# A change to a kernel

A Trainium2 kernel in Tile for eight cores. Each change is traced through the code before it is run; then its result is given, and at the end why.

## The inputs

From the reference program:

~~~python
D_MODEL = 1024
BATCH = 1
SEQ = 512
DEPTH = 2
GRID_W = 64
CTX_LEN = 256
HEAD_DIM = 64
NA_HEADS = 8
NA_WIDTH = NA_HEADS * HEAD_DIM
WIN_R = 8
WIN_C = 16
GQA_Q_HEADS = 8
GQA_KV_HEADS = 2
GQA_GROUP = GQA_Q_HEADS // GQA_KV_HEADS
GQA_WIDTH = GQA_Q_HEADS * HEAD_DIM
GQA_KV_WIDTH = GQA_KV_HEADS * HEAD_DIM
Q_BLOCK = 128
ROPE_THETA = 10000.0
ROT_AXIS = HEAD_DIM // 2
EPS = 1e-6
SPLIT_SIZES = (NA_WIDTH, NA_WIDTH, GQA_KV_WIDTH, GQA_KV_WIDTH,
               NA_WIDTH, GQA_WIDTH, NA_WIDTH, GQA_WIDTH, D_MODEL, D_MODEL)
KV_COLS = 2 * NA_WIDTH + 2 * GQA_KV_WIDTH
IN_COLS = sum(SPLIT_SIZES)
kernel_name = "hybrid_na_gqa_prefix_dit"
_drawn_inputs = setup_float32
def setup_float32(seed: int = 0) -> dict:
    key = jax.random.key(0)
    ks = jax.random.split(key, 16)
    f32 = jnp.float32
    nrm = lambda k, shape, s: jax.random.normal(k, shape, f32) * s
    return {
        "x": nrm(ks[0], (BATCH, SEQ, D_MODEL), 1.0),
        "c": nrm(ks[1], (BATCH, D_MODEL), 1.0),
        "ctx": nrm(ks[2], (BATCH, CTX_LEN, D_MODEL), 1.0),
        "c_ctx": nrm(ks[3], (D_MODEL,), 1.0),
        "w_ada": nrm(ks[4], (DEPTH, D_MODEL, 3 * D_MODEL), D_MODEL ** -0.5),
        "b_ada": nrm(ks[5], (DEPTH, 3 * D_MODEL), 0.02),
        "norm_g": 1.0 + nrm(ks[6], (DEPTH, D_MODEL), 0.05),
        "w_in": nrm(ks[7], (DEPTH, D_MODEL, IN_COLS), D_MODEL ** -0.5),
        "q_norm_a": 1.0 + nrm(ks[8], (DEPTH, HEAD_DIM), 0.05),
        "k_norm_a": 1.0 + nrm(ks[9], (DEPTH, HEAD_DIM), 0.05),
        "q_norm_b": 1.0 + nrm(ks[10], (DEPTH, HEAD_DIM), 0.05),
        "k_norm_b": 1.0 + nrm(ks[11], (DEPTH, HEAD_DIM), 0.05),
        "rpb": nrm(ks[12], (DEPTH, NA_HEADS, 2 * WIN_R - 1, 2 * WIN_C - 1), 0.1),
        "w_o_a": nrm(ks[13], (DEPTH, NA_WIDTH, D_MODEL), NA_WIDTH ** -0.5),
        "w_o_b": nrm(ks[14], (DEPTH, GQA_WIDTH, D_MODEL), GQA_WIDTH ** -0.5),
        "w_out": nrm(ks[15], (DEPTH, D_MODEL, D_MODEL), D_MODEL ** -0.5),
    }
def setup_float32(seed=0):
    import zlib
    import numpy as np
    out = dict(_drawn_inputs(seed))
    spreads = {}
    factors = {'b_ada': 3.645,
     'norm_g': 3.98,
     'q_norm_a': 8.0,
     'k_norm_a': 8.0,
     'q_norm_b': 8.0,
     'k_norm_b': 8.0,
     'rpb': 8.0}
    for name, (base, spread) in spreads.items():
        noise = np.random.default_rng([zlib.crc32(name.encode()), seed]).standard_normal(out[name].shape)
        drawn = base * np.exp(spread * noise) if base else spread * noise
        out[name] = __import__('jax').numpy.asarray(drawn.astype(out[name].dtype))
    for name, factor in factors.items():
        out[name] = (out[name] * factor).astype(out[name].dtype)
    return out
def setup_inputs():
    return {k: jnp.asarray(v).astype(jnp.bfloat16) for k, v in setup_float32(0).items()}
~~~

## The kernel

This version passes the check below.

~~~python
import numpy as np
import ml_dtypes
import concourse.tile as tile
import concourse.bass as bass
from concourse import mybir
AF = mybir.ActivationFunctionType
OP = mybir.AluOpType
AX = mybir.AxisListType
BF, F32, F32R, F16 = mybir.dt.bfloat16, mybir.dt.float32, mybir.dt.float32r, mybir.dt.float16
ALL = ("core_a", "core_b", "hbm")
G = [list(range(8))]
SL = [(0, 3), (1, 5), (3, 7), (5, 8)]
XL = [(0, 4), (0, 6), (2, 8), (4, 8)]
XO = [0, 4, 10, 16]
NEG = -1e30
LO, HI, FULL = slice(0, 64), slice(64, 128), slice(0, 128)
def input_shard_spec():
    return {
        "ctx": (None, ALL, None),
        "w_ada": (None, None, ALL),
        "b_ada": (None, ALL),
        "rpb": (None, ALL, None, None),
    }
def _tables():
    cst = np.zeros((128, 512), np.float32)
    cst[:, 0:128] = np.eye(128)
    cst[:, 128:256] = 1.0 / 1024
    cst[0:64, 256:320] = 1.0 / 64
    cst[64:128, 320:384] = 1.0 / 64
    cst[0:64, 384:448] = np.eye(64)
    for h in range(2):
        for a in range(2):
            for j in range(16):
                cst[64 + a * 32 + h * 16 + j, 384 + 64 + h * 32 + a * 16 + j] = 1.0
    cst = cst.astype(ml_dtypes.bfloat16)
    inv = 1.0 / (10000.0 ** (np.arange(16, dtype=np.float32) / 16))
    rope = np.ones((64, 2, 72), np.float32)
    for a, sl in enumerate((slice(0, 8), slice(8, 72))):
        ang = np.arange(sl.stop - sl.start, dtype=np.float32)[None] * inv[:, None].astype(np.float32)
        for h in range(2):
            s = slice(h * 32 + a * 16, h * 32 + a * 16 + 16)
            rope[s, 0, sl] = np.cos(ang)
            rope[s, 1, sl] = np.sin(ang) if h == 0 else -np.sin(ang)
    p = np.arange(128)
    kc0 = (p // 64) * 8 + p % 8
    mask = np.full((128, 20, 8), NEG, np.float32)
    for kt in range(4):
        for s in range(*XL[kt]):
            qc = s * 8 + np.arange(8)
            cs = np.clip(qc - 8, 0, 48)
            kc = 16 * kt + kc0
            ok = (kc[:, None] >= cs[None]) & (kc[:, None] < cs[None] + 16)
            mask[:, XO[kt] + s - XL[kt][0], :] = np.where(ok, 0.0, NEG)
    return cst, rope, mask.reshape(128, 160).astype(ml_dtypes.bfloat16)
def kernel(tc, ins, outs):
    nc = tc.nc
    v, sc, gp, pe = nc.vector, nc.scalar, nc.gpsimd, nc.tensor
    out = outs[0]
    x, c, ctx, c_ctx = ins["x"], ins["c"], ins["ctx"], ins["c_ctx"]
    w_ada, b_ada, norm_g, w_in = ins["w_ada"], ins["b_ada"], ins["norm_g"], ins["w_in"]
    pid = nc.partition_id()
    cst_np, rope_np, mask_np = _tables()
    cst_d = nc.inline_tensor(cst_np, name="cst_d")
    rope_d = nc.inline_tensor(rope_np, name="rope_d")
    mask_d = nc.inline_tensor(mask_np, name="mask_d")
    zero_d = nc.inline_tensor(np.zeros((2, 512), ml_dtypes.bfloat16), name="zero_d")
    rscr = nc.dram_tensor("rscr", (2, 512), BF, kind="Internal")
    escr = nc.dram_tensor("escr", (2, 16, 15, 32), BF, kind="Internal")
    with tc.sbuf_pool(name="sb", bufs=1) as sb, tc.psum_pool(name="ps", bufs=1) as psp, \
            tc.manual_schedule():
        sc.preload_act_table_set("natural_log_exp_and_others")
        PS = psp.tile([128, 4096], F32, name="PS")
        def B(i):
            return PS[:, 512 * i:512 * i + 512]
        def T(shape, dt, name):
            return sb.tile(shape, dt, name=name)
        cv2 = T([128, 2, 8], BF, "cv2")
        wada = T([128, 2, 8, 384], BF, "wada")
        wsrc = w_ada.rearrange("l (p k) c -> l p k c", p=128)
        cst = T([128, 512], BF, "cst")
        rows = T([32, 128], BF, "rows")
        rows2 = T([4, 128], BF, "rows2")
        xn = T([64, 1024], BF, "xn")
        cn = T([32, 1024], BF, "cn")
        nc.sync.dma_start(out=cv2[:, 0, :], in_=c[0, :].rearrange("(p k) -> p k", p=128))
        nc.scalar.dma_start(out=cv2[:, 1, :], in_=c_ctx[:].rearrange("(p k) -> p k", p=128))
        nc.sync.dma_start(out=wada[:, 0, 0:4], in_=wsrc[0, :, 0:4])
        nc.sync.dma_start(out=wada[:, 0, 4:8], in_=wsrc[0, :, 4:8])
        warm_ = T([128, 512], F16, "pt0")
        v.memset(warm_[:], 0.0)
        v.memset(rows[:], 0.0)
        nc.scalar.dma_start(out=cst[:], in_=cst_d[:, :])
        nc.scalar.dma_start(out=rows[16:22, :], in_=b_ada[:, :].flatten().rearrange("(r p) -> r p", p=128))
        nc.scalar.dma_start(out=rows[0:16, :], in_=norm_g[:, :].flatten().rearrange("(r p) -> r p", p=128))
        nc.sync.dma_start(out=xn[:], in_=x[0].rearrange("(r c) d -> r c d", c=64)[:, bass.ds(pid * 8, 8), :])
        WC = {n: T([128, 8, w], BF, "WC" + n) for n, w in (("k", 128), ("q", 128), ("v", 128), ("z", 128), ("g", 256))}
        WF = {n: T([128, 8, w], F32R, "WF" + n) for n, w in (("k", 128), ("q", 128), ("v", 128), ("z", 128), ("g", 256))}
        WO = T([128, 8, 1024], BF, "WO")
        WOUT = T([128, 8, 1024], BF, "WOUT")
        COLS = {"k": [(0, 1, 64), (1024, 4, 64)], "q": [(1280, 1, 64), (1792, 1, 64)],
                "v": [(512, 1, 64), (1152, 4, 64)], "z": [(2304, 1, 64), (2816, 1, 64)],
                "g": [(3328, 1, 128), (4352, 1, 128)]}
        def load_win(l, names):
            for nm in names:
                for i, (base, div, n) in enumerate(COLS[nm]):
                    off = (pid // div if div > 1 else pid) * n + base
                    nc.sync.dma_start(out=WC[nm][:, :, i * n:i * n + n],
                                      in_=w_in[l, :, bass.ds(off, n)].rearrange("(k p) c -> p k c", p=128))
        def conv(nm, e):
            if nm in "kq":
                e.tensor_copy(WF[nm][:, :, 0:64], WC[nm][:, :, 0:64])
                for h in range(2):
                    e.tensor_copy(WF[nm][:, :, 64 + 32 * h:96 + 32 * h].rearrange("p k (a j) -> p k a j", a=2),
                                  WC[nm][:, :, 64:128].rearrange("p k (a h j) -> p k h a j", a=2, h=2)[:, :, h])
            else:
                e.tensor_copy(WF[nm][:], WC[nm][:])
        def load_wo(l):
            for i in range(2):
                hs = slice(4 * i, 4 * i + 4)
                nc.sync.dma_start(out=WO[0:64, hs], in_=ins["w_o_a"][l].rearrange("(h p) c -> p h c", p=64)[:, hs])
                nc.sync.dma_start(out=WO[64:128, hs], in_=ins["w_o_b"][l].rearrange("(h p) c -> p h c", p=64)[:, hs])
        def load_wout(l):
            for i in range(4):
                hs = slice(2 * i, 2 * i + 2)
                nc.sync.dma_start(out=WOUT[:, hs], in_=ins["w_out"][l].rearrange("(k p) c -> p k c", p=128)[:, hs])
        nc.sync.dma_start(out=cn[:], in_=ctx[0])
        for r0, nm in ((0, "q_norm_"), (2, "k_norm_")):
            for i in range(2):
                nc.sync.dma_start(out=rows2[r0:r0 + 2, 64 * i:64 * i + 64], in_=ins[nm + "ab"[i]][:, :])
        load_win(0, "kq")
        mask = T([128, 20, 8], BF, "mask")
        TB = [T([128, 8, 32], BF, f"TB{l}") for l in range(2)]
        def load_tb(l):
            for g2 in range(2):
                nc.sync.dma_start(out=TB[l][g2 * 64:g2 * 64 + 64].rearrange("p a b -> p (a b)"),
                                  in_=bass.AP(escr, (l * 16 + g2 * 8) * 480, [[32, 8], [480, 8], [1, 256]]))
        cf = T([128, 128], F32R, "cf")
        eps = T([128, 1], F32, "eps")
        vec = T([128, 32], F32, "vec")
        qkv = T([128, 4], F32, "qkv")
        rope = T([128, 2, 72], F32, "rope")
        rg = T([128, 2, 2, 8], F32, "rg")
        XT = T([128, 8, 96], F32, "XT")
        XG = T([128, 8, 96], F32, "XG")
        c35 = T([128, 1], F32, "c35")
        QA, KA, QB, KB = (T([128, 768], F32R, n) for n in ("QA", "KA", "QB", "KB"))
        VA = T([128, 6, 128], F16, "VA")
        VB = T([128, 6, 128], F16, "VB")
        BIAS = T([128, 20, 8, 8], BF, "BIAS")
        MOD = [T([128, 8, 6], F32, f"MOD{l}") for l in range(2)]
        HF = [T([128, 8 * n, 8], F32R, f"HF{n}") for n in (64, 32)]
        AT = [T([128, 8, 96], F16, f"AT{l}") for l in range(2)]
        TG = [T([128, 8, 2, 96], F16, f"TG{l}") for l in range(2)]
        OUT_ = T([128, 8, 512], BF, "OUT")
        OUT = [OUT_[64 * i:64 * i + 64] for i in range(2)]
        hv = [HF[q][:].rearrange("p (R t) b -> p R t b", R=8) for q in range(2)]
        ident, on1024, bd64 = cst[:, 0:128], cst[:, 128:256], cf[:]
        zt = T([128, 768], F32, "zt")
        rt = T([128, 2, 2, 512], F32, "rt")
        sq = T([128, 8, 96], BF, "sq")
        rs = T([128, 96], F32, "rs")
        ht = zt[:].rearrange("p (b t) -> p b t", b=8)
        hf = [T([128, n, 8], F32R, f"hf{n}") for n in (64, 32)]
        sqk = [T([128, 512], F32R, f"sqk{i}") for i in range(2)]
        rq = [T([128, 512], F32, f"rq{i}") for i in range(2)]
        pt = [warm_] + [T([128, 512], F16, f"pt{i}") for i in range(1, 6)]
        mm_ = T([128, 4], F32, "mm_")
        ma, mb, mc = (T([128, 4], BF, n) for n in ("ma", "mb", "mc"))
        mbc = T([128, 4], BF, "mbc")
        vt = T([128, 768], F16, "vt")
        sz = T([128, 768], F32, "sz")
        lnd = T([128, 768], F32, "lnd")
        t2 = [lnd[:, 0:512], zt[:, 0:512]]
        att = T([128, 768], F16, "att")
        tg = [T([128, 8, 2, n], F16, f"tg{n}") for n in (64, 32)]
        sg = [T([128, 512], F32, f"sg{i}") for i in range(2)]
        t1 = [t[:] for t in sg]
        m1 = [T([128, 4, 96], F16, f"m1{i}") for i in range(2)]
        m2 = [T([128, 4, 96], F16, f"m2{i}") for i in range(2)]
        mg = T([128, 8, 96], F16, "mg")
        xf = T([128, 8, 64], BF, "xf")
        xo = sq[:].rearrange("p b t -> p (b t)")[:, 0:512]
        nc.gpsimd.dma_start(out=rscr[:, 8:473], in_=ins["rpb"][:, 0].rearrange("l a b -> l (a b)"))
        nc.gpsimd.dma_start(out=rscr[:, 0:8], in_=zero_d[:, 0:8])
        nc.gpsimd.dma_start(out=rscr[:, 473:512], in_=zero_d[:, 0:39])
        gp.memset(VA[:], 1.0)
        gp.memset(VB[:], 1.0)
        v.memset(sz[:], 0.0)
        v.memset(lnd[:], 1.0)
        for e, t, q in ((v, QA, HI), (v, QB, LO), (gp, KA, HI), (gp, KB, LO)):
            e.tensor_copy(t[q, :], sz[q, :])
        gp.memset(BIAS[:], NEG)
        cs_ = T([128, 2, 8], F32, "cs_")
        ce = T([128, 2, 8], F32, "ce")
        chl = T([128, 4, 8], F16, "chl")
        v.memset(eps[:], 1e-6)
        v.memset(c35[:], 35.0)
        v.tensor_scalar(cs_[:], cv2[:], -1.0, 80.0, op0=OP.mult, op1=OP.min)
        sc.activation(ce[:], cs_[:], AF.Exp)
        sc.activation(KA[64:65, :], lnd[64:65, :], AF.Copy)
        sc.activation(KB[0:1, :], lnd[0:1, :], AF.Copy)
        v.tensor_scalar(ce[:], ce[:], 1.0, None, op0=OP.add)
        v.reciprocal(ce[:], ce[:])
        v.tensor_tensor(out=cs_[:], in0=cv2[:], in1=ce[:], op=OP.mult)
        v.tensor_copy(chl[:, 0:2], cs_[:])
        v.tensor_tensor(out=chl[:, 2:4], in0=cs_[:], in1=chl[:, 0:2], op=OP.subtract)
        v.tensor_copy(cf[:], cst[:, 256:384])
        def warm(n, lhsT, rhs):
            w = B(3)
            for i in range(n):
                pe.matmul(w[:, 0:rhs.free_size()], lhsT=lhsT, rhs=rhs, start=True, stop=True)
        warm(11, warm_[:, 0:128], warm_[:])
        shared = [t[:] for t in MOD + HF + AT + TG + [OUT_]]
        with tc.collective(replica_groups=G, shared_outs=shared, sems=20) as cc:
            sems = iter(cc.sems)
            def bcast(dst, src, **kw):
                s = next(sems)
                inc = cc.remote_dma_broadcast_einops(dst, src, remote_sem=s, **kw)
                cc.wait_inc(s, inc, acquire=[dst])
            mods = {}
            def mod_part(l):
                mp = B(1)[:, 0:12].rearrange("p (b q) -> p b q", b=3)
                for b in range(3):
                    for k in range(8):
                        pe.matmul(mp[:, b], lhsT=wada[:, l, k, b * 128:b * 128 + 128], rhs=chl[:, :, k],
                                  start=(k == 0), stop=(k == 7))
                mm = T([128, 3, 4], F32, f"mm{l}")
                my = T([128, 3, 2], F32, f"my{l}")
                v.tensor_copy(mm[:], mp)
                v.tensor_tensor(out=my[:], in0=mm[:, :, 0:2], in1=mm[:, :, 2:4], op=OP.add)
                v.tensor_tensor(out=my[:], in0=my[:], in1=vec[:, 16 + 3 * l:19 + 3 * l].unsqueeze(2).to_broadcast([128, 3, 2]), op=OP.add)
                bcast(MOD[l][:], my[:].rearrange("p a b -> p (a b)"), repeat="R p f -> S p R f")
            def mod_use(l):
                md = MOD[l][:].rearrange("p r (b q) -> p (r b) q", q=2)
                gs = T([128, 8, 2], F32, f"gs{l}")
                v.scalar_tensor_tensor(gs[:], md[:, 8:16], 1.0, vec[:, 8 * l:8 * l + 8].unsqueeze(2).to_broadcast([128, 8, 2]), op0=OP.add, op1=OP.mult)
                gth = T([128, 8, 2], F32, f"gth{l}")
                v.tensor_scalar(gth[:], md[:, 16:24], 0.5, None, op0=OP.mult)
                mods[l] = (md[:, 0:8], gs, gth)
            vps = B(4)
            pe.matmul(vps[:, 0:32], lhsT=rows[:], rhs=ident[0:32, 0:32], start=True, stop=True)
            v.tensor_copy(vec[:], vps[:, 0:32])
            mod_part(0)
            for l in range(2):
                nc.sync.dma_start(out=escr[l], in_=bass.AP(rscr, l * 512, [[1, 16], [31, 15], [1, 32]]))
            load_win(0, "v")
            load_win(0, "z")
            nc.sync.dma_start(out=mask[:], in_=mask_d[:, :].rearrange("p (s c) -> p s c", c=8))
            load_tb(0)
            nc.sync.dma_start(out=rope[64:128], in_=rope_d[:, :, :])
            qb_ = T([128, 4], BF, "qb_")
            xps = PS[:, 2048:3072].rearrange("p (b t) -> p b t", b=8)
            for b in range(8):
                pe.matmul(xps[:, b, 0:64], lhsT=xn[:, b * 128:b * 128 + 128], rhs=ident[0:64, 0:64], start=True, stop=True)
            for b in range(8):
                pe.matmul(xps[:, b, 64:96], lhsT=cn[:, b * 128:b * 128 + 128], rhs=ident[0:32, 0:32], start=True, stop=True)
            for a, b in ((slice(0, 4), slice(4, 8)), (slice(4, 8), slice(0, 4))):
                sc.activation(sq[:, a], xps[:, a, 0:96], AF.Square)
                v.tensor_copy(XT[:, b], xps[:, b, 0:96])
            def make_qkv():
                pr = B(6)
                pe.matmul(pr[:, 0:4], lhsT=rows2[:], rhs=ident[0:4, 0:4], start=True, stop=True)
                v.tensor_copy(qb_[:], pr[:, 0:4])
                pr2 = B(7)
                pe.matmul(pr2[:, 0:4], lhsT=cst[:, 384:512], rhs=qb_[:], start=True, stop=True)
                v.tensor_scalar(qkv[:, 0:2], pr2[:, 0:2], 0.125, None, op0=OP.mult)
                v.tensor_copy(qkv[:, 2:4], pr2[:, 2:4])
            def scale_x(l, bs, q, e=v):
                s, n = (slice(64, 96), 32) if q else (slice(0, 64), 64)
                gs = mods[l][1]
                e.tensor_tensor(out=XG[:, bs, s], in0=XT[:, bs, s], in1=gs[:, bs, q:q + 1].to_broadcast([128, bs.stop - bs.start, n]), op=OP.mult)
            def norm_h(l):
                ms = B(1)
                for k in range(8):
                    pe.matmul(ms[:, 0:96], lhsT=on1024, rhs=sq[:, k], start=(k == 0), stop=(k == 7))
                sc.activation(rs[:], ms[:, 0:96], AF.Ln, bias=eps[:])
                sc.activation(rs[:], rs[:], AF.Exp, scale=-0.5)
                bc = lambda t, q, n: t[:, :, q:q + 1].to_broadcast([128, 8, n])
                if l == 0:
                    mod_use(0)
                    scale_x(0, slice(0, 8), 1)
                    scale_x(0, slice(0, 8), 0, gp)
                sh = mods[l][0]
                for q, t0, s in ((1, 0, slice(64, 96)), (0, 0, slice(0, 32)), (0, 32, slice(32, 64))):
                    d = hf[q][:, t0:t0 + 32].rearrange("p t b -> p b t")
                    v.tensor_tensor(out=ht[:, :, s], in0=XG[:, :, s], in1=rs[:, s].unsqueeze(1).to_broadcast([128, 8, 32]), op=OP.mult)
                    v.tensor_tensor(out=d, in0=ht[:, :, s], in1=bc(sh, q, 32), op=OP.add)
                bcast(hv[1].rearrange("p R t b -> p R (t b)"), hf[1][:].rearrange("p t b -> p (t b)"), repeat="R p f -> S p R f")
                for i in range(2):
                    ts = slice(32 * i, 32 * i + 32)
                    bcast(hv[0][:, :, ts].rearrange("p R t b -> p R (t b)"), hf[0][:, ts].rearrange("p t b -> p (t b)"), repeat="R p f -> S p R f")
                warm(20 if l else 14, on1024, sq[:].rearrange("p b t -> p (b t)")[:, 0:512])
            def bias_tables(l):
                for kt in range(4):
                    s0, s1 = SL[kt]
                    o = XO[kt] + s0 - XL[kt][0]
                    n = s1 - s0
                    hi = 32 - (s0 - (2 * kt - 1)) * 8
                    src = TB[l][:, ::-1, hi - 8 * n:hi][:, :, ::-1].rearrange("p r (s c) -> p s r c", c=8)
                    gp.tensor_tensor(out=BIAS[:, o:o + n], in0=src,
                                     in1=mask[:, o:o + n].unsqueeze(2).to_broadcast([128, n, 8, 8]), op=OP.add)
            for l in range(2):
                cq = l == 0
                xc = lambda t: t[:, 0:512].rearrange("p (R t) -> p R t", R=8)
                if l == 0:
                    conv("k", gp)
                    conv("q", gp)
                    norm_h(0)
                    conv("v", gp)
                    bias_tables(0)
                    conv("z", gp)
                    make_qkv()
                    sc.activation(WC["g"][0:1, 0, 0:1], HF[1][0:1, 0, 0:1].bitcast(F32), AF.Copy)
                    load_win(0, "g")
                    nc.sync.dma_start(out=wada[:, 1], in_=wsrc[1])
                    load_wo(0)
                    load_win(1, "kqvz")
                    load_wout(0)
                    load_tb(1)
                for j, gi in ((0, 2 + l), (1, l)):
                    v.tensor_scalar(rg[HI, j], rope[HI, :, 0:8], qkv[HI, gi:gi + 1], None, op0=OP.mult)
                    for a in range(2):
                        for i in range(2):
                            rr = rg[HI, j, a, 4 * i:4 * i + 4].unsqueeze(1).unsqueeze(3).to_broadcast([64, 8, 4, 8])
                            cc_ = rope[HI, a, 8:72].rearrange("p (s c) -> p s c", s=8).unsqueeze(2).to_broadcast([64, 8, 4, 8])
                            v.tensor_tensor(out=rt[HI, a, j, 256 * i:256 * i + 256].rearrange("p (s r c) -> p s r c", s=8, r=4),
                                            in0=rr, in1=cc_, op=OP.mult)
                def px(dst, nm, rhs, off=0):
                    for k in range(8):
                        pe.matmul(dst, lhsT=WF[nm][:, k, off:off + 128], rhs=rhs(k), start=(k == 0), stop=(k == 7))
                rc = lambda k: HF[1][:, :, k]
                rx = lambda i: (lambda k: hv[0][:, :, 32 * i:32 * i + 32, k])
                rfull = lambda k: HF[0][:, :, k]
                xi = lambda t, i: t.rearrange("p (R t) -> p R t", R=8)
                def kq(ps, rhs, q):
                    px(ps[:, 0:256], "k", rhs)
                    if q:
                        px(ps[:, 256:512], "q", rhs)
                def sumsq(n, i):
                    pe.matmul(B(5)[:, 0:n], lhsT=bd64, rhs=sqk[i % 2][:, 0:n], start=True, stop=True)
                    sc.activation(rq[i % 2][:, 0:n], B(5)[:, 0:n], AF.Ln, bias=eps[:])
                    sc.activation(rq[i % 2][:, 0:n], rq[i % 2][:, 0:n], AF.Exp, scale=-0.5)
                def square(ps, n, i):
                    sc.activation(sqk[i % 2][:, 0:n], ps[:, 0:n], AF.Square)
                KQ = ((KA, KB, 2 + l, slice(0, 256)), (QA, QB, l, slice(256, 512)))
                def scale(dst, ps, r, cols, gi, part):
                    v.scalar_tensor_tensor(dst, ps[part, cols], qkv[part, gi:gi + 1], r[part, cols], op0=OP.mult, op1=OP.mult)
                r8 = lambda t: t.rearrange("p (R t) -> p R t", R=8)
                def scale3(dst, ps, r, cols, gi, part):
                    v.scalar_tensor_tensor(dst, r8(ps[part, cols]), qkv[part, gi:gi + 1], r8(r[part, cols]), op0=OP.mult, op1=OP.mult)
                def chunk(t, i, part):
                    return t[part, 0:512].rearrange("p (R h t) -> p R h t", R=8, h=2)[:, :, i, :]
                def rope_b(i, ps, raw=None):
                    o2 = lambda t: t.rearrange("p (a t) -> p a t", a=2)
                    a, b = slice(64, 96), slice(96, 128)
                    tb = lambda f, s: rt[s, f, :, 256 * i:256 * i + 256]
                    v.tensor_tensor(out=o2(t1[i][HI]), in0=o2(ps[HI]), in1=tb(0, HI), op=OP.mult)
                    e, ps = (v, ps) if raw is None else (gp, raw)
                    e.tensor_tensor(out=o2(t2[i][a]), in0=o2(ps[b]), in1=tb(1, b), op=OP.mult)
                    e.tensor_tensor(out=o2(t2[i][b]), in0=o2(ps[a]), in1=tb(1, a), op=OP.mult)
                    gp.tensor_tensor(out=t1[i][HI], in0=t1[i][HI], in1=t2[i][HI], op=OP.add)
                def rope_s(i, r):
                    for TA, TB_, gi, cols in KQ:
                        gp.tensor_tensor(out=chunk(TB_, i, HI), in0=r8(t1[i][HI, cols]), in1=r8(r[HI, cols]), op=OP.mult)
                def pieces(nm, out_, rhs, off, ks):
                    for k in ks:
                        pe.matmul(out_, lhsT=WF[nm][:, k, off:off + 128], rhs=rhs(k), start=(k == 0), stop=(k == 7))
                def sig_a(ps, e):
                    sc.activation(e, ps, AF.Relu, bias=c35[:])
                def sig_b(e):
                    sc.activation(e, e, AF.Exp, scale=-1.0, bias=c35[:])
                    sc.activation(e, e, AF.Ln, bias=1.0)
                def sig_c(dst, e):
                    sc.activation(dst, e, AF.Exp, scale=-1.0)
                def mrow(b, row, cm, e=None):
                    mr = B(b)
                    for t, m in enumerate(cm):
                        pe.matmul(mr[0:1, t * 128:t * 128 + 128], lhsT=m, rhs=ident, start=True, stop=True)
                def max_a(qt, b):
                    ps = B(b)
                    ks = range(max(0, 2 * qt - 1), min(8, 2 * qt + 3))
                    n = len(ks) * 64
                    q = QA[0:64, qt * 128:qt * 128 + 128]
                    k0 = min(ks[0], 4)
                    w0 = 0 if qt else 256
                    win = lambda a, b: ps[:, w0 + (a - k0) * 64:w0 + (b - k0) * 64]
                    pe.matmul(ps[:, 256 - w0:512 - w0], lhsT=q, rhs=KA[0:64, 512:768], start=True, stop=True)
                    pe.matmul(win(k0, k0 + 4), lhsT=q, rhs=KA[0:64, k0 * 64:k0 * 64 + 256], start=True, stop=False)
                    for kt in range(max(0, qt - 1), min(4, qt + 2)):
                        a, b = max(2 * kt, ks[0]), min(2 * kt + 2, ks[-1] + 1)
                        o = XO[kt] + 2 * qt - XL[kt][0]
                        pe.matmul(win(a, b), lhsT=BIAS[:, o:o + 2].rearrange("p a b c -> p (a b c)"),
                                  rhs=ident[:, a * 64 - kt * 128:b * 64 - kt * 128], start=False, stop=(b > ks[-1]))
                    r0 = (ks[0] - k0) * 64
                    v.reduce_max(ma[:, qt:qt + 1], ps[:, r0:r0 + 256 + n], axis=AX.X)
                def max_b(t, b, pc_):
                    q = QB[64:128, t * 128:t * 128 + 128]
                    pe.matmul(pc_, lhsT=q, rhs=KB[64:128, 512:768], start=True, stop=True)
                    pe.matmul(B(b), lhsT=q, rhs=KB[64:128, 0:512], start=True, stop=True)
                    v.reduce_max(mb[:, t:t + 1], B(b), axis=AX.X)
                def max_bc(t, ps):
                    v.reduce_max(mbc[:, t:t + 2], ps.rearrange("p (t k) -> p t k", t=2), axis=AX.X)
                def max_c(i, TQ, TK, part, b):
                    for t in range(2):
                        pe.matmul(B(b)[:, 256 * t:256 * t + 256], lhsT=TQ[part, 512 + t * 128:640 + t * 128], rhs=TK[part, 512:768], start=True, stop=True)
                def max_cr(i, b):
                    v.reduce_max(mc[:, 2 * i:2 * i + 2], B(b).rearrange("p (t k) -> p t k", t=2), axis=AX.X)
                def probs(i, b, TQ, TK, kt, q0, q1, bias):
                    n = q1 - q0
                    qs = q0 if n >= 256 else min(q0, 256)
                    st = B(b)[:, q0 - qs:q0 - qs + n]
                    pe.matmul(B(b)[:, 0:max(n, 256)], lhsT=TK[:, kt * 128:kt * 128 + 128], rhs=TQ[:, qs:qs + max(n, 256)], start=True, stop=(bias is None))
                    if bias is not None:
                        pe.matmul(st, lhsT=ident, rhs=bias, start=False, stop=True)
                    sc.activation(pt[i][:, 0:n], st, AF.Exp)
                KTS = (4, 5, 0, 1, 2, 3)
                def pa(i, b):
                    kt = KTS[i]
                    if kt < 4:
                        s0, s1 = SL[kt]
                        o = XO[kt] + s0 - XL[kt][0]
                        probs(i, b, QA, KA, kt, s0 * 64, s1 * 64, BIAS[:, o:o + s1 - s0].rearrange("p a b c -> p (a b c)"))
                    else:
                        probs(i, b, QA, KA, kt, 0, 512, None)
                def pva(i):
                    kt = KTS[i]
                    s0, s1 = SL[kt] if kt < 4 else (0, 8)
                    pe.matmul(oa[:, s0 * 64:s1 * 64], lhsT=VA[:, kt], rhs=pt[i][:, 0:(s1 - s0) * 64], start=(i == 0), stop=(i == 5))
                def pb(i, b):
                    probs(i, b, QB, KB, KTS[i], 0, 512, None)
                def pvb(i):
                    pe.matmul(ob[:, 0:512], lhsT=VB[:, KTS[i]], rhs=pt[i][:], start=(i == 0), stop=(i == 5))
                def inv(o_, num, den, cols):
                    sc.activation(lnd[num, cols], o_[den], AF.Ln)
                    sc.activation(lnd[num, cols], lnd[num, cols], AF.Exp, scale=-1.0)
                def gate(o_, num, cols):
                    v.tensor_tensor(out=sz[num, cols], in0=sz[num, cols], in1=o_[num], op=OP.mult)
                def post(num, cols):
                    v.tensor_tensor(out=att[num, cols], in0=lnd[num, cols], in1=sz[num, cols], op=OP.mult)
                nz = 768 if cq else 512
                X, XC = slice(0, 512), slice(512, 768)
                pc, p0, p1 = B(4), B(6), B(7)
                nc_ = 512 if cq else 256
                vt_, zw = PS[:, 0:768], PS[:, 1024:1792]
                kq(pc, rc, cq)
                square(pc, nc_, 0)
                pieces("v", vt_[:, XC], rc, 0, range(0, 6))
                sumsq(nc_, 0)
                pieces("v", vt_[:, XC], rc, 0, range(6, 8))
                kq(p0, rx(0), True)
                square(p0, 512, 1)
                raw = XG[:].rearrange("p b t -> p (b t)")[:, 0:512]
                sc.activation(raw[HI], p0[HI], AF.Copy)
                for TA, TB_, gi, cols in KQ[:2 if cq else 1]:
                    scale(TA[LO, XC], pc, rq[0], cols, gi, LO)
                    scale(TB_[HI, XC], pc, rq[0], cols, gi, HI)
                if cq:
                    pieces("z", zw[:, XC], rc, 0, range(0, 5))
                sumsq(512, 1)
                rope_b(0, p0, raw)
                kq(p1, rx(1), True)
                square(p1, 512, 0)
                for TA, TB_, gi, cols in KQ:
                    scale3(chunk(TA, 0, LO), p0, rq[1], cols, gi, LO)
                rope_s(0, rq[1])
                if cq:
                    pieces("z", zw[:, XC], rc, 0, range(5, 8))
                pieces("z", zw[:, X], rfull, 0, range(0, 2 if cq else 3))
                sumsq(512, 0)
                rope_b(1, p1)
                pieces("z", zw[:, X], rfull, 0, range(2 if cq else 3, 8))
                for TA, TB_, gi, cols in KQ:
                    scale3(chunk(TA, 1, LO), p1, rq[0], cols, gi, LO)
                rope_s(1, rq[0])
                zr = XG[:].rearrange("p b t -> p (b t)")
                sig_a(zw[:, 0:nz], zr[:, 0:nz])
                sc.activation(sz[:, 0:nz], zr[:, 0:nz], AF.Exp, scale=-1.0, bias=c35[:])
                sc.activation(sz[:, 0:nz], sz[:, 0:nz], AF.Ln, bias=1.0)
                sc.activation(sz[:, 0:nz], sz[:, 0:nz], AF.Exp, scale=-1.0)
                if l == 0:
                    conv("g", gp)
                    load_win(1, "g")
                gp.tensor_scalar(zr[:, 0:nz], zr[:, 0:nz], -35.0, None, op0=OP.add)
                gp.tensor_tensor(out=sz[:, 0:nz], in0=sz[:, 0:nz], in1=zr[:, 0:nz], op=OP.mult)
                pieces("v", vt_[:, X], rfull, 0, range(0, 3))
                for t in range(4):
                    max_a(t, 4 + t)
                max_b(0, 4, B(2)[:, 0:256])
                pieces("v", vt_[:, X], rfull, 0, range(3, 5))
                max_b(1, 5, B(2)[:, 256:512])
                max_bc(0, B(2))
                pieces("v", vt_[:, X], rfull, 0, range(5, 7))
                mrow(7, None, [ma[:, t:t + 1] for t in range(4)])
                sc.activation(QA[64:65, X], B(7)[0:1, :], AF.Copy, scale=-1.0)
                max_b(2, 4, B(2)[:, 0:256])
                pieces("v", vt_[:, X], rfull, 0, range(7, 8))
                sc.activation(vt[:], vt_, AF.Copy)
                pa(0, 5)
                max_b(3, 6, B(2)[:, 256:512])
                max_bc(2, B(2))
                v.tensor_tensor(out=mb[:], in0=mb[:], in1=mbc[:], op=OP.max)
                pa(1, 7)
                vp = vt_.rearrange("p (t c) -> p t c", t=6)
                for t in range(6):
                    pe.matmul(vp[:, t], lhsT=vt[:, t * 128:t * 128 + 128], rhs=ident, start=True, stop=True)
                sc.activation(VA[:, :, 0:64], vp[:, :, 0:64], AF.Copy)
                sc.activation(VB[:, :, 64:128], vp[:, :, 64:128], AF.Copy)
                oa, ob, oc = B(0), B(2), B(1)
                pieces("g", B(3), rfull, 0, range(0, 2))
                pa(2, 4)
                pva(0)
                pa(3, 5)
                pva(1)
                mrow(6, None, [mb[:, t:t + 1] for t in range(4)])
                v.tensor_scalar(QB[0:1, X], B(6)[0:1, :], -1.0, None, op0=OP.mult)
                pa(4, 7)
                pva(2)
                pa(5, 4)
                pva(3)
                if cq:
                    max_c(0, QA, KA, LO, 5)
                    max_cr(0, 5)
                    max_c(1, QB, KB, HI, 7)
                    max_cr(1, 7)
                pva(4)
                pva(5)
                v.reciprocal(lnd[LO, X], oa[HI])
                pb(0, 6)
                pb(1, 4)
                pb(2, 5)
                if cq:
                    mrow(1, None, [mc[:, t:t + 1] for t in range(4)])
                    sc.activation(QA[64:65, XC], B(1)[0:1, 0:256], AF.Copy, scale=-1.0)
                pieces("g", B(3), rfull, 0, range(2, 4))
                pvb(0)
                pb(3, 7)
                if cq:
                    sc.activation(QB[0:1, XC], B(1)[0:1, 256:512], AF.Copy, scale=-1.0)
                pvb(1)
                pb(4, 6)
                pvb(2)
                pb(5, 4)
                pvb(3)
                if cq:
                    ptc = [T([128, 512], F16, f"ptc{i}") for i in range(2)]
                    for i, b in ((0, 5), (1, 7)):
                        for j, (TQ, TK) in enumerate(((QA, KA), (QB, KB))):
                            pe.matmul(B(b)[:, 256 * j:256 * j + 256], lhsT=TK[:, 512 + i * 128:640 + i * 128], rhs=TQ[:, XC], start=True, stop=True)
                pvb(4)
                pvb(5)
                gate(oa, LO, X)
                post(LO, X)
                sc.activation(lnd[HI, X], ob[LO], AF.Ln)
                gate(ob, HI, X)
                sc.activation(lnd[HI, X], lnd[HI, X], AF.Exp, scale=-1.0)
                post(HI, X)
                bcast(AT[l][:, :, 0:64], att[:, X].rearrange("p (s f) -> p s f", s=8), rearrange="R p S f -> S p R f")
                pieces("g", B(3), rfull, 0, range(4, 8))
                if cq:
                    for i, b in ((0, 5), (1, 7)):
                        sc.activation(ptc[i][:], B(b), AF.Exp)
                    for j, V_ in enumerate((VA, VB)):
                        for i in range(2):
                            pe.matmul(oc[:, 256 * j:256 * j + 256], lhsT=V_[:, 4 + i], rhs=ptc[i][:, 256 * j:256 * j + 256], start=(i == 0), stop=(i == 1))
                    inv(oc[:, 0:256], LO, HI, XC)
                    inv(oc[:, 256:512], HI, LO, XC)
                    gate(oc[:, 0:256], LO, XC)
                    gate(oc[:, 256:512], HI, XC)
                    post(LO, XC)
                    post(HI, XC)
                    bcast(AT[l][:, :, 64:96], att[:, XC].rearrange("p (s f) -> p s f", s=8), rearrange="R p S f -> S p R f")
                v3 = lambda t: t.rearrange("p (s f) -> p s f", s=8)
                sc.activation(tg[0][:, :, 0, :], v3(B(3)), AF.Tanh, scale=0.5)
                px(B(4), "g", rfull, 128)
                sc.activation(tg[0][:, :, 1, :], v3(B(4)), AF.Tanh, scale=0.5)
                bcast(TG[l][:, :, :, 0:64], tg[0][:], rearrange="R p S j f -> S p R j f")
                if cq:
                    for j in range(2):
                        px(B(6)[:, 256 * j:256 * j + 256], "g", rc, 128 * j)
                    sc.activation(tg[1][:].rearrange("p s j f -> p j s f"), B(6).rearrange("p (j s f) -> p j s f", j=2, s=8), AF.Tanh, scale=0.5)
                    bcast(TG[l][:, :, :, 64:96], tg[1][:], rearrange="R p S j f -> S p R j f")
                sc.preload_act_table_set("natural_log_exp_and_others")
                if l == 0:
                    mod_part(1)
                    for nm in "kqvz":
                        conv(nm, gp)
                    bias_tables(1)
                    conv("g", gp)
                n = 96 if cq else 64
                oo = [[B(b).rearrange("p (b t) -> p b t", b=4) for b in bs] for bs in ((5, 7), (4, 6))]
                for b in range(8):
                    for h in range(8):
                        for i, r in ((0, LO), (1, HI)):
                            pe.matmul(oo[b // 4][i][:, b % 4, 0:n], lhsT=WO[r, h, b * 128:b * 128 + 128], rhs=AT[l][r, h, 0:n], start=(h == 0), stop=(h == 7))
                    if b % 4 == 3:
                        i = b // 4
                        bs = slice(4 * i, 4 * i + 4)
                        v.scalar_tensor_tensor(m1[i][:, :, 0:n], TG[l][:, bs, 0, 0:n], 1.0, oo[i][0][:, :, 0:n], op0=OP.add, op1=OP.mult)
                        v.scalar_tensor_tensor(m2[i][:, :, 0:n], TG[l][:, bs, 1, 0:n], 1.0, oo[i][1][:, :, 0:n], op0=OP.add, op1=OP.mult)
                        v.tensor_tensor(out=mg[:, bs, 0:n], in0=m1[i][:, :, 0:n], in1=m2[i][:, :, 0:n], op=OP.add)
                gt = mods[l][2]
                if l == 0:
                    mod_use(1)
                for b in range(8):
                    ot = B((0, 1, 2, 3, 5, 7, 4, 6)[b])[:, 0:n]
                    for k in range(8):
                        pe.matmul(ot, lhsT=WOUT[:, k, b * 128:b * 128 + 128], rhs=mg[:, k, 0:n], start=(k == 0), stop=(k == 7))
                    for q, s in ((0, slice(0, 64)), (1, slice(64, 96)))[:2 if cq else 1]:
                        v.scalar_tensor_tensor(XT[:, b, s], ot[:, s], gt[:, b, q:q + 1], XT[:, b, s], op0=OP.mult, op1=OP.add)
                    if l == 0:
                        sc.activation(sq[:, b], XT[:, b], AF.Square)
                        if b % 4 == 3:
                            for q in range(2):
                                scale_x(1, slice(b - 3, b + 1), q)
                    else:
                        sc.activation(xf[:, b], XT[:, b, 0:64], AF.Copy)
                        if b % 4 == 3:
                            i = b // 4
                            fp = B(i)
                            for j in range(4):
                                pe.matmul(fp[64 * i:64 * i + 64, j * 128:j * 128 + 128], lhsT=xf[:, 4 * i + j], rhs=ident, start=True, stop=True)
                            v.tensor_copy(xo[64 * i:64 * i + 64], fp[64 * i:64 * i + 64, :])
                            bcast(OUT[i], xo[64 * i:64 * i + 64], repeat="R p f -> S p R f")
                if l == 0:
                    norm_h(1)
                    gp.tensor_copy(WO[0:1, 0, 0:1], HF[0][0:1, 511, 0:1].bitcast(F32))
                    load_wo(1)
                    load_wout(1)
        for i in range(2):
            ov = out[0, :, 512 * i:512 * i + 512].rearrange("(r s c) d -> r c s d", r=8, s=8)
            for r in range(8):
                (nc.sync if r % 2 else nc.scalar).dma_start(out=ov[r], in_=OUT[i][r * 8:r * 8 + 8])
~~~

## The check

Each version is built for the chip and then run in the instruction-level simulator with its race detector on. The run must end, and the outputs must be finite and agree with the reference within bounds. A version can fail by a data race, a semaphore race, a deadlock, NaN or inf, wrong values, a read of memory that it has not written, or a refusal by the build. The simulator fills memory that was never written with NaN and refuses most reads of bytes that still belong to an earlier tile. Tile gives a tile its slot at its first write; tiles of one tag take their slots in the order in which the code first writes them, while other ready work may be reordered; a deadlock over slots is found when the kernel is built.

## Change 1, to the kernel above

~~~diff
--- before.py
+++ after.py
@@ -51,7 +51,11 @@
             kc = 16 * kt + kc0
             ok = (kc[:, None] >= cs[None]) & (kc[:, None] < cs[None] + 16)
             mask[:, XO[kt] + s - XL[kt][0], :] = np.where(ok, 0.0, NEG)
-    return cst, rope, mask.reshape(128, 160).astype(ml_dtypes.bfloat16)
+    late = np.zeros((128, 704), ml_dtypes.bfloat16)
+    late[:, 0:256] = cst[:, 256:512]
+    late[:, 256:416] = mask.reshape(128, 160).astype(ml_dtypes.bfloat16)
+    late[64:128, 416:704] = rope.reshape(64, 144).view(ml_dtypes.bfloat16)
+    return np.ascontiguousarray(cst[:, 0:256]), late
 def kernel(tc, ins, outs):
     nc = tc.nc
     v, sc, gp, pe = nc.vector, nc.scalar, nc.gpsimd, nc.tensor
@@ -59,12 +63,11 @@
     x, c, ctx, c_ctx = ins["x"], ins["c"], ins["ctx"], ins["c_ctx"]
     w_ada, b_ada, norm_g, w_in = ins["w_ada"], ins["b_ada"], ins["norm_g"], ins["w_in"]
     pid = nc.partition_id()
-    cst_np, rope_np, mask_np = _tables()
+    cst_np, late_np = _tables()
     cst_d = nc.inline_tensor(cst_np, name="cst_d")
-    rope_d = nc.inline_tensor(rope_np, name="rope_d")
-    mask_d = nc.inline_tensor(mask_np, name="mask_d")
-    zero_d = nc.inline_tensor(np.zeros((2, 512), ml_dtypes.bfloat16), name="zero_d")
-    rscr = nc.dram_tensor("rscr", (2, 512), BF, kind="Internal")
+    late_d = nc.inline_tensor(late_np, name="late_d")
+    zero_d = nc.inline_tensor(np.zeros((3, 47), ml_dtypes.bfloat16), name="zero_d")
+    rscr = nc.dram_tensor("rscr", (1, 3 * 512), BF, kind="Internal")
     escr = nc.dram_tensor("escr", (2, 16, 15, 32), BF, kind="Internal")
     with tc.sbuf_pool(name="sb", bufs=1) as sb, tc.psum_pool(name="ps", bufs=1) as psp, \
             tc.manual_schedule():
@@ -77,7 +80,8 @@
         cv2 = T([128, 2, 8], BF, "cv2")
         wada = T([128, 2, 8, 384], BF, "wada")
         wsrc = w_ada.rearrange("l (p k) c -> l p k c", p=128)
-        cst = T([128, 512], BF, "cst")
+        cst = T([128, 256], BF, "cst")
+        late = T([128, 704], BF, "late")
         rows = T([32, 128], BF, "rows")
         rows2 = T([4, 128], BF, "rows2")
         xn = T([64, 1024], BF, "xn")
@@ -87,11 +91,16 @@
         nc.sync.dma_start(out=wada[:, 0, 0:4], in_=wsrc[0, :, 0:4])
         nc.sync.dma_start(out=wada[:, 0, 4:8], in_=wsrc[0, :, 4:8])
         warm_ = T([128, 512], F16, "pt0")
+        v.memset(rows[:], 0.0)
         v.memset(warm_[:], 0.0)
-        v.memset(rows[:], 0.0)
+        gp.dma_start(out=rows[16:22, :], in_=b_ada[:, :].flatten().rearrange("(r p) -> r p", p=128))
+        gp.dma_start(out=rows[0:16, :], in_=norm_g[:, :].flatten().rearrange("(r p) -> r p", p=128))
+        gp.dma_start(out=bass.AP(rscr, 0, [[512, 3], [1, 47]]), in_=zero_d[:, :])
+        gp.dma_start(out=bass.AP(rscr, 47, [[512, 2], [1, 465]]), in_=ins["rpb"][:, 0].rearrange("l a b -> l (a b)"))
+        for r0, nm in ((0, "q_norm_"), (2, "k_norm_")):
+            for i in range(2):
+                gp.dma_start(out=rows2[r0:r0 + 2, 64 * i:64 * i + 64], in_=ins[nm + "ab"[i]][:, :])
         nc.scalar.dma_start(out=cst[:], in_=cst_d[:, :])
-        nc.scalar.dma_start(out=rows[16:22, :], in_=b_ada[:, :].flatten().rearrange("(r p) -> r p", p=128))
-        nc.scalar.dma_start(out=rows[0:16, :], in_=norm_g[:, :].flatten().rearrange("(r p) -> r p", p=128))
         nc.sync.dma_start(out=xn[:], in_=x[0].rearrange("(r c) d -> r c d", c=64)[:, bass.ds(pid * 8, 8), :])
         WC = {n: T([128, 8, w], BF, "WC" + n) for n, w in (("k", 128), ("q", 128), ("v", 128), ("z", 128), ("g", 256))}
         WF = {n: T([128, 8, w], F32R, "WF" + n) for n, w in (("k", 128), ("q", 128), ("v", 128), ("z", 128), ("g", 256))}
@@ -124,12 +133,11 @@
                 hs = slice(2 * i, 2 * i + 2)
                 nc.sync.dma_start(out=WOUT[:, hs], in_=ins["w_out"][l].rearrange("(k p) c -> p k c", p=128)[:, hs])
         nc.sync.dma_start(out=cn[:], in_=ctx[0])
-        for r0, nm in ((0, "q_norm_"), (2, "k_norm_")):
-            for i in range(2):
-                nc.sync.dma_start(out=rows2[r0:r0 + 2, 64 * i:64 * i + 64], in_=ins[nm + "ab"[i]][:, :])
         load_win(0, "kq")
-        mask = T([128, 20, 8], BF, "mask")
+        mask = late[:, 256:416].rearrange("p (s c) -> p s c", c=8)
         TB = [T([128, 8, 32], BF, f"TB{l}") for l in range(2)]
+        def load_escr(l):
+            nc.sync.dma_start(out=escr[l], in_=bass.AP(rscr, 39 + 512 * l, [[1, 16], [31, 15], [1, 32]]))
         def load_tb(l):
             for g2 in range(2):
                 nc.sync.dma_start(out=TB[l][g2 * 64:g2 * 64 + 64].rearrange("p a b -> p (a b)"),
@@ -138,7 +146,7 @@
         eps = T([128, 1], F32, "eps")
         vec = T([128, 32], F32, "vec")
         qkv = T([128, 4], F32, "qkv")
-        rope = T([128, 2, 72], F32, "rope")
+        rope = late[:, 416:704].bitcast(F32).rearrange("p (f n) -> p f n", f=2)
         rg = T([128, 2, 2, 8], F32, "rg")
         XT = T([128, 8, 96], F32, "XT")
         XG = T([128, 8, 96], F32, "XG")
@@ -180,11 +188,6 @@
         mg = T([128, 8, 96], F16, "mg")
         xf = T([128, 8, 64], BF, "xf")
         xo = sq[:].rearrange("p b t -> p (b t)")[:, 0:512]
-        nc.gpsimd.dma_start(out=rscr[:, 8:473], in_=ins["rpb"][:, 0].rearrange("l a b -> l (a b)"))
-        nc.gpsimd.dma_start(out=rscr[:, 0:8], in_=zero_d[:, 0:8])
-        nc.gpsimd.dma_start(out=rscr[:, 473:512], in_=zero_d[:, 0:39])
-        gp.memset(VA[:], 1.0)
-        gp.memset(VB[:], 1.0)
         v.memset(sz[:], 0.0)
         v.memset(lnd[:], 1.0)
         for e, t, q in ((v, QA, HI), (v, QB, LO), (gp, KA, HI), (gp, KB, LO)):
@@ -204,11 +207,12 @@
         v.tensor_tensor(out=cs_[:], in0=cv2[:], in1=ce[:], op=OP.mult)
         v.tensor_copy(chl[:, 0:2], cs_[:])
         v.tensor_tensor(out=chl[:, 2:4], in0=cs_[:], in1=chl[:, 0:2], op=OP.subtract)
-        v.tensor_copy(cf[:], cst[:, 256:384])
         def warm(n, lhsT, rhs):
             w = B(3)
             for i in range(n):
                 pe.matmul(w[:, 0:rhs.free_size()], lhsT=lhsT, rhs=rhs, start=True, stop=True)
+        v.memset(VA[:], 1.0)
+        v.memset(VB[:], 1.0)
         warm(11, warm_[:, 0:128], warm_[:])
         shared = [t[:] for t in MOD + HF + AT + TG + [OUT_]]
         with tc.collective(replica_groups=G, shared_outs=shared, sems=20) as cc:
@@ -241,13 +245,10 @@
             pe.matmul(vps[:, 0:32], lhsT=rows[:], rhs=ident[0:32, 0:32], start=True, stop=True)
             v.tensor_copy(vec[:], vps[:, 0:32])
             mod_part(0)
-            for l in range(2):
-                nc.sync.dma_start(out=escr[l], in_=bass.AP(rscr, l * 512, [[1, 16], [31, 15], [1, 32]]))
-            load_win(0, "v")
-            load_win(0, "z")
-            nc.sync.dma_start(out=mask[:], in_=mask_d[:, :].rearrange("p (s c) -> p s c", c=8))
+            load_win(0, "vz")
+            load_escr(0)
+            nc.sync.dma_start(out=late[:], in_=late_d[:, :])
             load_tb(0)
-            nc.sync.dma_start(out=rope[64:128], in_=rope_d[:, :, :])
             qb_ = T([128, 4], BF, "qb_")
             xps = PS[:, 2048:3072].rearrange("p (b t) -> p b t", b=8)
             for b in range(8):
@@ -258,11 +259,12 @@
                 sc.activation(sq[:, a], xps[:, a, 0:96], AF.Square)
                 v.tensor_copy(XT[:, b], xps[:, b, 0:96])
             def make_qkv():
+                v.tensor_copy(cf[:], late[:, 0:128])
                 pr = B(6)
                 pe.matmul(pr[:, 0:4], lhsT=rows2[:], rhs=ident[0:4, 0:4], start=True, stop=True)
                 v.tensor_copy(qb_[:], pr[:, 0:4])
                 pr2 = B(7)
-                pe.matmul(pr2[:, 0:4], lhsT=cst[:, 384:512], rhs=qb_[:], start=True, stop=True)
+                pe.matmul(pr2[:, 0:4], lhsT=late[:, 128:256], rhs=qb_[:], start=True, stop=True)
                 v.tensor_scalar(qkv[:, 0:2], pr2[:, 0:2], 0.125, None, op0=OP.mult)
                 v.tensor_copy(qkv[:, 2:4], pr2[:, 2:4])
             def scale_x(l, bs, q, e=v):
@@ -307,8 +309,8 @@
                     conv("q", gp)
                     norm_h(0)
                     conv("v", gp)
+                    conv("z", gp)
                     bias_tables(0)
-                    conv("z", gp)
                     make_qkv()
                     sc.activation(WC["g"][0:1, 0, 0:1], HF[1][0:1, 0, 0:1].bitcast(F32), AF.Copy)
                     load_win(0, "g")
@@ -316,6 +318,7 @@
                     load_wo(0)
                     load_win(1, "kqvz")
                     load_wout(0)
+                    load_escr(1)
                     load_tb(1)
                 for j, gi in ((0, 2 + l), (1, l)):
                     v.tensor_scalar(rg[HI, j], rope[HI, :, 0:8], qkv[HI, gi:gi + 1], None, op0=OP.mult)
~~~

### Trace

1. The hunks in order.
 - `_tables`: returns `cst[:, 0:256]` and a packed bf16 `late` [128, 704] holding cst 256:512, mask and rope.
 - Constants: `late_d` replaces `rope_d` and `mask_d`; `zero_d` is (3, 47); `rscr` is (1, 1536).
 - Tiles: `cst` [128, 256], new `late` [128, 704].
 - Front loads: `rows` and `rows2` DMAs now issue from gp, and the `rscr` DMAs, already on gp, now stand here; the two v memsets swap.
 - `mask` and `rope` become views of `late`; `load_escr(l)` is new, with base 39 + 512·l.
 - VA and VB memsets move from gp to v; the early `cf` copy goes.
 - Queue: `load_win(0, "vz")`, `load_escr(0)`, `late`, `load_tb(0)`.
 - `make_qkv`: copies `cf` and reads `late[:, 128:256]`.
 - `conv("z")` precedes `bias_tables(0)`; `load_escr(1)` stands before `load_tb(1)`.

2. Packing. `late[:, 0:256] = cst[:, 256:512]` runs after `cst` has become bf16, so columns 0:128 are the old 256:384 (the two 1/64 blocks) and 128:256 are the old 384:512. The mask takes 20·8 = 160 columns, 256:416. Rope is 2·72 = 144 fp32 values per partition, viewed as 288 bf16, and 704 − 416 = 288, on rows 64:128. All three widths agree.

3. Views. `late[:, 416:704].bitcast(F32)` starts at byte 832, which is 208·4, and the row pitch 1408 B is 352·4. The result is [128, 144], split by `"p (f n) -> p f n"` into [128, 2, 72]. Reads are `rope[HI, :, 0:8]` and `rope[HI, a, 8:72]`, on partitions 64:128, where the data sits. The Trainium skill's SBUF page requires an operand to start at a multiple of its element size; 832 + 32 for column 8 is one. The view stays aligned and in range.

4. Do bf16 halves of fp32 make trouble? Low halves of cos and sin are arbitrary 16-bit patterns, and some can have bits 14..7 all ones, a NaN or inf as bf16. The instruction handling them under that dtype is only `nc.sync.dma_start(out=late[:], in_=late_d[:, :])`, with equal dtypes on both sides, hence a copy without a cast. Compute reads use `late[:, 0:128]`, `late[:, 128:256]` and mask as bf16, all finite (mask at most 1e30 in magnitude), and rope as F32, also finite. No compute operand reads a half. Whether a copied pattern is ever tested for finiteness is not shown by a printed line; this remains an uncertainty, not a finding.

5. Rscr layout. Zero rows fall at 0..46, 512..558 and 1024..1070. Rpb rows have 15·31 = 465 values, at 47..511 and 559..1023. The old read started at l·512 with values 8 further on; the new base 39 + 512·l puts the values 8 further on again (47, 559). The farthest read offset is 15 + 14·31 + 31 = 480. For l = 0 it covers 39..519: eight zeros, 465 values, zeros 512..519. For l = 1 it covers 551..1031: zeros 551..558, values to 1023, zeros 1024..1031. Every byte read is written, and the tail zeros match the old ones. The two writes touch disjoint bytes and end within 1536.

6. Who orders the DRAM reads? `load_escr` issues on sync and reads what two gp DMAs wrote. The DMA page of the Trainium skill says queue order does not order such a pair; a completion wait must. Tile derives that wait from the accesses to the same handle `rscr`, whose read range overlaps both writes. Likewise `load_tb(1)` follows `load_escr(1)` through `escr[1]`: base (16 + 8·g2)·480, reach 7·32 + 7·480 + 255 = 3839, within its 3840. `load_tb(0)` touches `escr[0]` only, so the later fill of `escr[1]` leaves nothing unwritten early.

7. Rows and rows2. `v.memset(rows[:], 0.0)` precedes both gp DMAs, into rows 16:22 (768 = 6·128 for the sharded b_ada) and 0:16 (2048 = 16·128). Rows 22:32 stay zero, so the transposing matmul over `rows[:]` sees only written values. Four gp DMAs write `rows2` rows 0:2 and 2:4 in both halves, covering [4, 128] before `make_qkv`. None casts, and GpSimd may issue plain copies.

8. Could gp, now heavier, stall in a cycle? Its first DMA waits for a v memset standing at the head of v. The next gp work, copies into KA and KB from `sz`, waits for `v.memset(sz[:], 0.0)`, and no v instruction before that waits on gp. On sync, `load_escr(0)` waits on the gp DMAs, which precede any gp wait on sync data. The chain runs one way.

9. VA and VB. Their memsets on v are written before `warm(11, ...)` in program order, long before `sc.activation(VA[:, :, 0:64], ...)`, which overwrites half and leaves columns 64:128 at 1.0; VB keeps 0:64. These are F16 SBUF writes, legal on VectorE. Tile orders the later ACT write and the PE read after them. In layer 1 the one-halves are untouched.

10. `cf`. Its only reader is `bd64` in `sumsq`. `make_qkv()` runs in the l == 0 block before the first `sumsq`, and its first line copies `late[:, 0:128]`. Earlier warms use `on1024` = `cst[:, 128:256]`, inside the narrowed cst, and `ident` is 0:128. No remaining line names a cst column past 256. The late DMA waits on nothing that `make_qkv` produces.

11. Conv order. `load_win(0, "vz")` iterates v, then z, the same loads as before. `conv("z", gp)` reads WC z, and `load_win(1, "kqvz")` is later in the code, so it overwrites after the conv. `bias_tables(0)` needs mask and TB0, both loaded earlier on sync, before any load that waits for gp. Swapping two independent gp blocks closes cleanly.

12. Space: cst −512 B, mask −320 B, rope −576 B, late +1408 B, sum 0. The PSUM banks and the collective's 20 semaphores are unchanged.

13. Weighing. No fault follows from the printed lines. The riskiest access is the packed rope read through `.bitcast(F32)`; offset 832, width 288 and the HI rows close its values. The new rscr base closes by the range 39..519. What remains is the bf16-typed copy of fp32 bits and the builder's handling of the size-changing view. The forecast is a pass.

Verdict before the run: it passes the check (chance of passing: 80 in 100).

### Result

The version produced NaN or inf.

~~~text
concourse.bass_interp.WorkerFailure: Worker process crashed during simulation: 1 (exit code 1), 2 (exit code 1), 3 (exit code 1), 4 (exit code 1), 5 (exit code 1), 6 (exit code 1), 7 (exit code 1), 8 (exit code 1)
Worker 1 raised bass_rust.NonfiniteError: late_d has 164 nan elements, 0.18199573863636362%
(The other workers' errors are in this exception's `raised`, and on stderr.)
~~~

## Trying a fix

Every worker fails because `late_d`, read as bf16, has 164 nan elements, 0.18199573863636362% of its 128 x 704 = 90112. The mask and cst columns are finite, so these patterns come from `late[64:128, 416:704] = rope.reshape(64, 144).view(ml_dtypes.bfloat16)`. That line of the change splits each fp32 cos or sin into two bf16 halves; a low half whose exponent bits are all ones is NaN when it has a nonzero mantissa. The old `rope_d` was fp32 and finite. A repair can give the constant a dtype under which every element is finite. An fp32 view does: rope words regain their values, and a pair of bf16 values takes its exponent from a finite upper half. Typing only the constant and its DMA as fp32 keeps the packed tile and its views.

~~~diff
--- before.py
+++ after.py
@@ -56,5 +56,5 @@
     late[:, 256:416] = mask.reshape(128, 160).astype(ml_dtypes.bfloat16)
     late[64:128, 416:704] = rope.reshape(64, 144).view(ml_dtypes.bfloat16)
-    return np.ascontiguousarray(cst[:, 0:256]), late
+    return np.ascontiguousarray(cst[:, 0:256]), late.view(np.float32)
 def kernel(tc, ins, outs):
     nc = tc.nc
@@ -248,5 +248,5 @@
             load_win(0, "vz")
             load_escr(0)
-            nc.sync.dma_start(out=late[:], in_=late_d[:, :])
+            nc.sync.dma_start(out=late[:].bitcast(F32), in_=late_d[:, :])
             load_tb(0)
             qb_ = T([128, 4], BF, "qb_")
~~~

`late_d` becomes fp32 [128, 352], the same 1408 bytes per row, and `late[:].bitcast(F32)` matches it, so the DMA casts nothing. All its fp32 words are finite. The later bf16 reads touch only cst and mask columns, and rope is read as F32. The size-changing bitcast already got past the build for `rope`. SBUF space and DMA count are unchanged. A fault in the moved DMAs or `rscr` layout could have been hidden, but their ranges close, so a pass is likely. Chance of passing: 87 in 100.

The patched version passed the check.

The pass confirms that `late_d` declared as fp32 meets the check, and that `late[:].bitcast(F32)` builds as a DMA destination. The same bytes reach `late` by the same DMA, so the patch only quiets the check; it gives up no packing and adds no order. "Every worker fails because `late_d`" goes too far: all eight crashed, but only Worker 1's error is printed. The patched version was not run on a chip.

## Why change 1 failed

The message fits this rule: the operand that a plain DMA copy reads is tested for finiteness in the dtype of the view through which it is read, and `in_=late_d[:, :]` takes no bitcast, so the late DMA reads the constant as bf16. The separate fp32 `rope_d` kept each cos and sin whole before the change. One value shows the split: cos at position 2 for j = 15 is 0x3F7FFFFF, so element 420 of row 79 is 0xFFFF.

On a chip the copy moves the same bytes without a cast either way.

The trace in hindsight. Step 4 stood at the fault and left it. It said that some halves "can have bits 14..7 all ones, a NaN or inf as bf16", then set it aside because "No compute operand reads a half" and called it "an uncertainty, not a finding". It never computed whether such a pattern occurs in the table. One trial value settles that: cos(2·10000^(-15/16)) rounds to 0x3F7FFFFF, whose low half is 0xFFFF.

Step 13 then ranked the bitcast read as riskiest and kept the copy only as a leftover doubt. The bitcast was sound: the patched version still reads `rope` through it and passes. The counts in steps 2, 5 and 12 hold.

Step 11 has a false clause that decided nothing: it says that mask and TB0 load "before any load that waits for gp", yet `load_escr(0)` stands ahead of both on sync and, as step 8 says, waits for the gp DMAs. Those stand first on gp, so no cycle follows. Step 10 says that the warms before `make_qkv` use `on1024`; that holds for the one in `norm_h(0)`, while `warm(11, ...)` reads `warm_` and no `cst` column, which decides nothing either.

To carry over. When fp32 tables are packed into a bf16 constant by a view, test every element that an instruction or a DMA reads for finiteness in the dtype of the view through which it is read; the low half of a value just below 1 is a good first trial: this simulator tested `late_d` as bf16 because the DMA reads it through `late_d[:, :]`, without a bitcast.
